# A change to a kernel

A Trainium2 kernel in raw Bass. Each change is traced through the code before it is run; then its result is given, and at the end why.

## The inputs

From the reference program:

~~~python
D_MODEL = 1024
BATCH = 1
SEQ = 1024
DEPTH = 2
N_MIXERS = 2
GRID_W = 64
N_MEM = 256
MEM_HEADS = 4
MEM_DH = 64
MEM_W = MEM_HEADS * MEM_DH
NA_HEADS = 12
NA_DH = 64
NA_W = NA_HEADS * NA_DH
WIN_H_MAX = 8
WIN_W = 16
ML_HEADS = 4
ML_DH = 192
ML_W = ML_HEADS * ML_DH
CONV_K = 5
CHUNK = 128
MIX_W = NA_W + MEM_W
N_EXPERTS = 16
N_GROUPS = 4
EXPERTS_PER_GROUP = N_EXPERTS // N_GROUPS
TOP_K = 2
D_EXPERT = 512
MOE_BLOCK = 128
ALPHA = (2 * DEPTH) ** 0.25
BETA = (8 * DEPTH) ** -0.25
LN_EPS = 1e-5
CHUNK_2 = 64
Q_BLOCK = 128
EPS = 1e-6
ROPE_THETA = 10000.0
RET_HEADS = 4
RET_HEAD_DIM = 64
RET_WIDTH = RET_HEADS * RET_HEAD_DIM
MLA_HEADS = 8
MLA_NOPE = 64
MLA_ROPE = 32
MLA_V = 64
MLA_WIDTH = MLA_HEADS * MLA_V
MLA_Q_RANK = 256
MLA_KV_RANK = 128
GLA_HEADS = 4
GLA_DK = 32
GLA_DV = 64
GLA_KWIDTH = GLA_HEADS * GLA_DK
GLA_WIDTH = GLA_HEADS * GLA_DV
GLA_GATE_RANK = 16
GLA_TAU = 16.0
MIX_WIDTH = RET_WIDTH + MLA_WIDTH + GLA_WIDTH
_drawn_inputs = setup_inputs
def setup_inputs(seed=0):
    out = dict(first_inputs(seed))
    for name, value in second_inputs(seed + 1).items():
        if name != "x":
            out[name + "_2"] = value
    return out
def setup_inputs(seed=0):
    import zlib
    import numpy as np
    out = dict(_drawn_inputs(seed))
    spreads = {}
    factors = {'mem_ln_g': 3.775,
     'mem_ln_b': 3.294,
     'na_rpb': 4.027,
     'ml_skip': 4.178,
     'norm_w_2': 6.975,
     'ada_b_2': 2.887,
     'mla_q_norm_2': 8.0,
     'w_uq_2': 2.735,
     'mla_kv_norm_2': 8.0,
     'gla_b_g2_2': 8.0,
     'gla_norm_2': 8.0,
     'final_norm_2': 2.885}
    for name, (base, spread) in spreads.items():
        noise = np.random.default_rng([zlib.crc32(name.encode()), seed]).standard_normal(out[name].shape)
        drawn = base * np.exp(spread * noise) if base else spread * noise
        out[name] = jnp.asarray(drawn.astype(out[name].dtype))
    for name, factor in factors.items():
        out[name] = (out[name] * factor).astype(out[name].dtype)
    return out
~~~

## The kernel

This version passes the check below. Parts that the changes do not touch are left out, as marked.

~~~python
from contextlib import contextmanager
import numpy as np
import concourse.bass as bass
from concourse import mybir
F32 = mybir.dt.float32
F32R = mybir.dt.float32r
I32 = mybir.dt.int32
U32 = mybir.dt.uint32
ALU = mybir.AluOpType
ACT = mybir.ActivationFunctionType
AX = mybir.AxisListType
P = 128
D = 1024
SEQ = 1024
TILES = SEQ // P
KT = D // P
BANK = 512
BANKS = 8
# ... lines 19 to 36 left out
KB = 1024
BASE = 16512
AT_X = 0
AT_XT = 32 * KB
AT_WORK = 64 * KB
# ... lines 42 to 44 left out
        self.io, self.mem = io, mem
# ... lines 46 to 55 left out
def stage(nc, *names, until_here=()):
    sems = [nc.alloc_semaphore(f"{n}_{nc.next_id()}") for n in names]
    with nc.Block() as block:
        yield block, dict(zip(names, sems))
    nc.clear_and_free_semaphores(sems + list(until_here))
    nc.all_engine_barrier()
# ... lines 62 to 64 left out
    def at(self, name, offset, shape, dtype=F32):
        self.n += 1
        size = int(np.prod(shape[1:])) * 4
        assert offset + size <= 207 * KB, (name, offset, size)
        return self.nc.alloc_sbuf_tensor_at(f"{name}_{self.n}", list(shape), dtype, offset=BASE + offset)
# ... lines 70 to 95 left out
    half = 32
# ... lines 97 to 111 left out
def copy_out(eng, dst, src, scale=None):
    if eng.engine == mybir.EngineType.Activation:
        return eng.activation(dst, src, ACT.Copy, scale=1.0 if scale is None else scale)
# ... lines 115 to 128 left out
def project(nc, core, chunks, slots, x, lows=None, highs=None, beside=None, front=None, ahead=0, modulation=None, prefetched=None):
# ... lines 130 to 138 left out
        loaded = [s["weights_loaded0"], s["weights_loaded1"]]
# ... lines 140 to 299 left out
        def _(act):
            if front:
                front.modulate(act, s)
            if split_x:
                for high, whole in zip(x.high, x.whole):
                    act.activation(high, whole, ACT.Copy).then_inc(s["x_high"], 1)
            if modulation:
                modulation.activate(act, s)
            empty(act, 1)
        if beside and beside.USES_POOL:
            @block.gpsimd
            def _(pool):
                beside.pool(pool, s)
# ... lines 313 to 315 left out
    core.const_table = core.mem.at("consts", AT_CONST, [P, CONST_COLS])
    core.const_end = AT_CONST + (CONST_COLS * 4 + 63) // 64 * 64
    at = 0
    core.c = {}
    for name, v in CONSTS.items():
        core.c[name] = core.const_table[:, at:at + v.shape[1]]
# ... lines 322 to 333 left out
        unit = 2.0 ** (e - bits + 1)
# ... lines 335 to 338 left out
    m, io = core.mem, core.io
    T = N_MEM // P
    W = AT_WORK
# ... lines 342 to 345 left out
    gain = m.at("mem_gain", W + 80 * KB, [P, KT])
    bias = m.at("mem_bias", W + 80 * KB + 64, [P, KT])
    stats = m.at("mem_stats", W + 81 * KB, [P, T, 2, 6])
    mv = m.at("mem_mv", W + 81 * KB + 128, [P, T, 2])
    rstd = m.at("mem_rstd", W + 81 * KB + 192, [P, T])
# ... lines 351 to 462 left out
            step = Steps(dve, s["steps"])
# ... lines 464 to 508 left out
        for half in range(SEQ // BANK):
# ... lines 510 to 521 left out
        self.core, self.first_job, self.last_job = core, 0, last_job
        m = core.mem
        self.turned = m.at("rpb_turned", AT_X + 20 * KB, [P, RPB_H, GRID_W])
# ... lines 525 to 566 left out
def neighbourhood(nc, core, qT, kT, v, v_odd, bias, mixT):
    m = core.mem
    units = [(r, pair) for pair in range(PAIRS) for rows in NA_GROUPS for r in rows]
    U = len(units)
    PER = 4
    KEYS = WIN_H * GRID_W
    NP = 4
# ... lines 574 to 627 left out
            def turn(u):
                pe.wait_ge(s["probs_ready"], u + 1)
                if u >= 2:
                    pe.wait_ge(s["turned_copied"], u - 1)
                for c in range(KEYS // P):
                    mm = pe.transpose(t_bank[u % 2][:, c * P:(c + 1) * P], probs[u % NP][:, c * P:(c + 1) * P], core.c["ident"])
                mm.then_inc(s["turned"], 1)
# ... lines 635 to 722 left out
def memory_attention(nc, core, qT, outT, base, weights, early):
    m = core.mem
    U = TILES
    NP = 3
    W = MEM_HEADS * N_MEM
# ... lines 728 to 739 left out
        def _(sp):
            for dst, view in weights.loads[0]:
                sp.dma_start(dst, view).then_inc(s["out_weights"], 16)
            sp.wait_ge(s["out_weights"], 16 * len(weights.loads[0]))
# ... lines 744 to 754 left out
            def turn(u):
                pe.wait_ge(s["exps_ready"], u + 1)
                for c in range(MEM_HEADS * CH):
                    if u >= 1 and c % 4 == 0:
                        pe.wait_ge(s["turned_copied"], 2 * (u - 1) + c // 4 + 1)
                    mm = pe.transpose(t_bank[c // 4][:, (c % 4) * P:(c % 4 + 1) * P], probs[:, u % NP, c * P:(c + 1) * P], core.c["ident"])
                    if c % 4 == 3:
                        mm.then_inc(s["turned"], 1)
# ... lines 763 to 826 left out
        def _(pool):
            for k in range(len(early.whole)):
                take_high(pool, early.high[k], early.whole[k]).then_inc(s["early_high"], 1)
                pool.wait_ge(s["early_high"], k + 1)
                leave_low(pool, early.low[k], early.whole[k], early.high[k]).then_inc(s["early_low"], 1)
# ... lines 832 to 846 left out
    scale = -(HEAD ** -0.5)
# ... lines 848 to 865 left out
    project(nc, core, chunks, slots, x, lows, highs, beside=BiasTable(core, before_last), ahead=2, modulation=core.modulations[0])
    bias = m.at("na_bias", AT_X, [P, 3, 2, RPB_H, GRID_W])
# ... lines 868 to 873 left out
    for half in range(2):
        raw = m.at("w_out", AT_WORK + (32 + 16 * half) * KB, [P, KT, BANK])
# ... lines 876 to 879 left out
    weights = OutWeights(loads, raws, lows, highs, False)
# ... lines 881 to 884 left out
def make_core(nc, io):
    core = Core(io, Memory(nc))
    core.psum = nc.alloc_psum_tensor("psum", [P, BANKS, BANK], F32)
    core.bank = [core.psum[:, i, :] for i in range(BANKS)]
    core.rpb_pad = nc.dram_tensor("rpb_pad", (NA_HEADS, RPB_H, 2 * GRID_W), F32, kind="Internal").ap()
    core.bias_rows = nc.dram_tensor("bias_rows", (PAIRS, P, RPB_H * GRID_W), F32, kind="Internal").ap()
    core.mod_gates = nc.dram_tensor("mod_gates", (DEPTH, D), F32, kind="Internal").ap()
    core.token_rows = nc.dram_tensor("token_rows", (SEQ, D), F32, kind="Internal").ap()
    core.expert_rows = nc.dram_tensor("expert_rows", (33 * P, D), F32, kind="Internal").ap()
    core.gate_rows = nc.dram_tensor("gate_rows", (P, 6, SEQ), F32, kind="Internal").ap()
    place_constants(core)
    core.mem_kT = core.mem.at("mem_kT", core.const_end, [P, 2, N_MEM])
    core.mem_v = core.mem.at("mem_v", core.const_end + 2 * KB, [P, N_MEM // P, MEM_W])
    core.const_end += 4 * KB
    core.router_w = core.mem.at("router_w", core.const_end + 9 * KB, [P, KT, 32])
    core.router_b = core.mem.at("router_b", core.const_end + 10 * KB, [P, N_EXPERTS])
    core.cos = core.mem.at("cos", core.const_end + 2 * KB, [P, TILES, 32])
    core.sin = core.mem.at("sin", core.const_end + 3 * KB, [P, TILES, 32])
    core.rstd = core.mem.at("rstd", core.const_end + 768, [P, TILES])
# ... lines 904 to 906 left out
TOP_K = 2
# ... lines 908 to 910 left out
class Modulation:
# ... lines 912 to 915 left out
    SUMS = 2
# ... lines 917 to 921 left out
        self.core, self.l, self.pace = core, l, pace
# ... lines 923 to 928 left out
        self.shift, self.scale = self.cols[:, 0:KT], self.cols[:, KT:2 * KT]
# ... lines 930 to 934 left out
        self.steps = 0
    def load(self, sp, s, c):
        io, l = self.core.io, self.l
# ... lines 938 to 960 left out
    def weigh(self, dve, s, n):
        if n == self.last + 4:
            self.finish(dve, s)
        for c in self.due.get(n, ()):
            self.weigh_chunk(dve, s, c)
# ... lines 966 to 995 left out
    def finish(self, dve, s):
        step = Steps(dve, s["mod_steps"])
        dve.wait_ge(s["ada_summed"], self.CHUNKS)
        dve.tensor_tensor(self.gate[:, :], self.gate_banks.rearrange("p b n -> p (b n)"), self.gate[:, :], ALU.add).then_inc(s["gate_ready"], 1)
        step.settle(dve.tensor_tensor(self.cols[:, :], self.col_bank, self.b_col[:, :], ALU.add))
        step.settle(dve.scalar_tensor_tensor(out=self.scale, in0=self.scale, scalar=1.0, in1=self.w_col[:, :], op0=ALU.add, op1=ALU.mult))
# ... lines 1002 to 1007 left out
    stats = m.at("ln_stats", top, [P, TILES, 2, 6])
    mv = m.at("ln_mv", top + 512, [P, TILES, 2])
    rstd = m.at("ln_rstd", top + 640, [P, TILES])
# ... lines 1011 to 1019 left out
        def _(sp):
            for t in range(TILES):
                sp.dma_start(x[:, t, :], source[t * P:(t + 1) * P, :]).then_inc(s[f"x_loaded{t}"], 16)
            for dst, view in weights.loads[1]:
                sp.dma_start(dst, view).then_inc(s["weights_loaded"], 16)
            sp.dma_start(g_rows[:, :], broadcast_rows(gain)).then_inc(s["vectors_loaded"], 16)
            sp.dma_start(b_rows[:, :], broadcast_rows(bias)).then_inc(s["vectors_loaded"], 16)
            for t in range(TILES):
                sp.wait_ge(s["rows_done"], t + 1)
                sp.dma_start(spill[t * P:(t + 1) * P, :], x[:, t, :]).then_inc(s["rows_stored"], 16)
            sp.wait_ge(s["rows_stored"], 16 * TILES)
# ... lines 1031 to 1066 left out
            summed = Steps(dve, s["summed"])
            measured = Steps(dve, s["measured"])
            inverted = Steps(dve, s["inverted"])
# ... lines 1070 to 1132 left out
    TILES = TILES // 2
# ... lines 1134 to 1136 left out
        self.gain, self.bias = core.io["ln_g"][layer, 1], core.io["ln_b"][layer, 1]
# ... lines 1138 to 1140 left out
        self.vectors_loaded = nc.alloc_semaphore(f"early_vectors_loaded_{layer}")
# ... lines 1142 to 1146 left out
class GatheredNorm:
    LAG = 2
# ... lines 1149 to 1151 left out
    def __init__(self, core, x, xT, picks, w, early, source, spill, following=None):
        m = core.mem
        top = core.const_end
        self.core, self.x, self.xT, self.picks, self.w, self.early = core, x, xT, picks, w, early
# ... lines 1156 to 1158 left out
        self.rstd = m.at("ln_rstd", top + 128, [P, TILES])
# ... lines 1160 to 1181 left out
        core, x, xT, diag, bufs, LAG = self.core, self.x, self.xT, self.diag, self.picks.bufs, self.LAG
        def turn(t):
            pe.wait_ge(s["rows_done"], t + 1)
            if t >= 2:
                pe.wait_ge(s["emptied"], t - 1)
            for k in range(KT):
                mm = pe.transpose(self.turn_banks(t)[:, k // 4, (k % 4) * P:(k % 4 + 1) * P], x[:, t, k * P:(k + 1) * P], core.c["ident"])
            mm.then_inc(s["turned"], 1)
# ... lines 1190 to 1205 left out
        core, x, xT, off, rstd, rms, LAG = self.core, self.x, self.xT, self.off, self.rstd, self.core.rstd, self.LAG
# ... lines 1207 to 1229 left out
        core, x, xT, w, LAG = self.core, self.x, self.xT, self.w, self.LAG
        total, off, rstd, junk, diag, rms, rms_junk = self.total, self.off, self.rstd, self.junk, self.diag, core.rstd, self.rms_junk
# ... lines 1232 to 1273 left out
def moe(nc, core, layer, x, xT, turned, following=None):
# ... lines 1275 to 1282 left out
    loaded = [[nc.alloc_semaphore(f"{part}_loaded{i}_{layer}") for part in ("gate", "up", "down")] for i in range(2)]
# ... lines 1284 to 1291 left out
        self.core, self.bufs, self.slots = core, bufs, slots
# ... lines 1293 to 1298 left out
def route(nc, core, x, xT, slots, wts, ids, bounds, parts, loaded):
# ... lines 1300 to 1329 left out
    raw = tmp([P, TOP_K, TILES])
# ... lines 1331 to 1342 left out
        def _(sp):
            load_expert(sp, parts, 0, loaded)
# ... lines 1345 to 1372 left out
        def _(act):
            act.activation(total[:, 0:1], core.c["ones"][:, 0:1], ACT.Sigmoid).then_inc(s["table_ready"], 1)
            for half in range(2):
                act.wait_ge(s["logits_ready"], half + 1)
                act.activation(partial[:, half * BANK:(half + 1) * BANK], b[3 + half][:, :], ACT.Copy).then_inc(s["logits_copied"], 1)
            act.wait_ge(s["logits_summed"], 1)
            act.activation(scores[:, :], b[0][:, 0:TE], ACT.Sigmoid).then_inc(s["scores_ready"], 1)
            act.wait_ge(s["ids_spread"], 1)
            act.activation(found[:, :], b[5][:, 0:P], ACT.Copy).then_inc(s["ids_copied"], 1)
        @block.vector
        def _(dve):
            step = Steps(dve, s["steps"])
# ... lines 1385 to 1417 left out
            step.settle(dve.tensor_tensor_scan(ends[:, :], core.c["ones"][:, 0:16], more[:, :], 0.0, ALU.add, ALU.add))
# ... lines 1419 to 1446 left out
def run_experts(nc, core, ids, bounds, parts, loaded, early, norm):
    m = core.mem
    W = parts[0]
# ... lines 1450 to 1460 left out
    PIECES = len(slices) // 3
# ... lines 1462 to 1492 left out
        def _(sp):
            for e in range(1, N_EXPERTS):
                if e == 1:
                    sp.wait_ge(s["rows_gathered"], 16)
                else:
                    sp.wait_ge(s["out_ready"], end_of(sp, e - 2) * 2 + 2)
                load_expert(sp, parts, e, loaded)
            sp.wait_ge(s["out_ready"], end_of(sp, N_EXPERTS - 2) * 2 + 2)
            early.load(sp)
            norm.sync(sp, s)
# ... lines 1503 to 1672 left out
ML_HEADS = 4
ML_DH = 192
ML_W = ML_HEADS * ML_DH
HF = ML_DH // 2
ML_TILES = ML_W // P
CONV_K = 5
DIRS = 2
STREAMS = DIRS * TILES * ML_HEADS
IEXP, CEXP, WEXP, FLOOR = range(4)
def stream(direction, chunk, head):
    return (direction * TILES + chunk) * ML_HEADS + head
def columns_of(vector):
    return vector.rearrange("(n p) -> p n", p=P)
# ... lines 1686 to 1708 left out
def ml_layer(nc, core, x, xT, rings, prefetched):
    m = core.mem
    W = AT_WORK
    slots, lows, highs = rings
    xmT = m.at("ml_xmT", W + 32 * KB, [P, ML_TILES, SEQ])
    xcT = m.at("ml_xcT", W + 64 * KB, [P, ML_TILES, SEQ])
# ... lines 1715 to 1727 left out
    jobs = [feature_jobs(0, 2, P, into(c)) for c in range(3)] + [feature_jobs(0, 2, P, keep_z(c)) for c in range(3)]
    jobs += [feature_jobs(0, 1, 16, keep_gates) + feature_jobs(16, 1, P, keep_qm(0)), feature_jobs(0, 1, P, keep_qm(1))]
    chunks = [(w[:, :, lo:hi], js) for (lo, hi), js in zip(ml_columns(core), jobs)]
    project(nc, core, chunks, slots, x_parts, lows, highs, beside=Conv(core, xmT, xcT, z_tiles), modulation=core.modulations[1], prefetched=prefetched)
    vals = m.at("ml_v", AT_XT, [P, TILES, ML_HEADS, ML_DH + 1])
    wq = HeadWeights(core)
# ... lines 1734 to 1740 stand in the diff
                 tiles_of(m.at("ml_xc_high", AT_XT, [P, ML_TILES, SEQ], F32R)) + tiles_of(m.at("ml_mem_high", W + 48 * KB, [P, 2, SEQ], F32R)))
    early = Halves(mix.whole[0:ML_TILES], mix.low[0:ML_TILES], mix.high[0:ML_TILES])
    loads, raws, lows, highs = [], [], [], []
    for half, at in enumerate((W, W + 96 * KB)):
        raw = m.at("ml_w_out", at, [P, KT, BANK])
        loads.append([(raw[:, :, :], rows_of(core.io["w_out"][1])[:, :, half * BANK:(half + 1) * BANK])])
        raws.append(tiles_of(raw))
# ... lines 1748 to 1750 left out
    weights = OutWeights(loads, raws, lows, highs, False)
    memory_attention(nc, core, qm, memT, W + 20 * KB, weights, early)
    return mix, weights
class Conv:
    USES_POOL, USES_TENSOR = False, False
# ... lines 1756 to 1759 left out
        self.core, self.xmT, self.xcT, self.z_tiles = core, xmT, xcT, z_tiles
        self.first_job = 18
        self.taps = core.mem.at("conv_w", core.const_end, [P, ML_TILES, CONV_K])
        self.bias = core.mem.at("conv_b", core.const_end + 256, [P, ML_TILES])
        self.added = 0
    def load(self, sp, s):
        io = self.core.io
        with sp.bass.allow_non_contiguous_dma(reason="a few weights a partition"):
# ... lines 1768 to 1790 left out
    def tile(self, dve, s, n):
        xmT, xcT, taps = self.xmT, self.xcT, self.taps
# ... lines 1793 to 1796 left out
        for j in others:
# ... lines 1798 to 1801 left out
            ins = dve.scalar_tensor_tensor(out=xcT[:, n, to], in0=xmT[:, n, of], scalar=taps[:, n, j:j + 1],
# ... lines 1803 to 1816 left out
def gates_and_values(nc, core, gatesT, wq, xmT, vals):
# ... lines 1818 to 1824 left out
    S = STREAMS
    H = S // 2
# ... lines 1827 to 1842 left out
    E = tile("exps", 4 * S)
# ... lines 1844 to 1852 left out
    with stage(nc, "weights_loaded", "weights_cleared", "values_ready", "values_copied", "loaded", "gates_turned", "steps", "exps", "abs_ready", "log_ready", "summands_ready", "sums_ready", "a_ready", "a_turned",
               "cummax_ready", "cummax_turned", "diag_ready", "peaks_ready", "exponents_ready", "exps_ready", "neg_ready", "neg_turned") as (block, s):
        @block.sync
        def _(sp):
            sp.dma_start(gb[:, :], broadcast_rows(core.io["ml_gate_b"][0].rearrange("g h -> (g h)"))).then_inc(s["loaded"], 16)
            wq.load(sp, s["weights_loaded"])
# ... lines 1859 to 1891 left out
        def _(act):
            act.wait_ge(s["abs_ready"], 1)
            act.activation(ab[:, :], ab[:, :], ACT.Exp, scale=-1.0).then_inc(s["exps"], 1)
            act.wait_ge(s["exps"], 1)
            act.activation(ab[:, :], ab[:, :], ACT.Ln, bias=c["ones"][:, 0:1]).then_inc(s["log_ready"], 1)
            for n, (h, t) in enumerate(pieces):
                act.wait_ge(s["values_ready"], n + 1)
                act.activation(vals[:, t, h, 0:ML_DH], bank[5 + n % v_banks][:, 0:ML_DH], ACT.Copy).then_inc(s["values_copied"], 1)
            act.wait_ge(s["exponents_ready"], 1)
            act.activation(E[:, :], E[:, :], ACT.Exp).then_inc(s["exps_ready"], 1)
        @block.vector
        def _(dve):
# ... lines 1904 to 1934 left out
            for n in range(TILES):
                for d in range(DIRS):
                    chunk = n if d == 0 else TILES - 1 - n
                    step.mark(dve.tensor_tensor(ul[:, col(d, chunk)], mc[:, col(d, chunk)], bank[3][:, col(d, chunk)], ALU.max))
                dve.wait_ge(s["steps"], step.n)
                if n < TILES - 1:
                    for d in range(DIRS):
                        chunk, after = (n, n + 1) if d == 0 else (TILES - 1 - n, TILES - 2 - n)
# ... lines 1943 to 1951 left out
            dve.tensor_tensor(E[:, FLOOR * S:(FLOOR + 1) * S], nu[:, :], b[:, :], ALU.subtract).then_inc(s["exponents_ready"], 1)
            dve.wait_ge(s["neg_turned"], 1)
            step.settle(dve.tensor_copy(nuT[:, :], bank[4][0:S, 0:P]))
        @block.gpsimd
        def _(pool):
            wq.clear(pool, s["weights_cleared"])
# ... lines 1958 to 1969 stand in the diff
        return self.order.index((kind, i))
    def two_earlier(self, kind, H, i):
        n = len(self.order) * H + self.at(kind, i) - 2
        if n < 0:
            return None
        H0, at = divmod(n, len(self.order))
        kind0, i0 = self.order[at]
        return kind0, self.count(kind0, H0, i0)
def heads(nc, core, xcT, wq, vals, table, hs):
    m = core.mem
    W = AT_WORK
    U = DIRS * TILES
    V = U - DIRS
    DV = ML_DH + 1
    qT = [m.at("ml_qT", W + at * KB, [HF, 2, SEQ]) for at in (32, 96)]
    kT = m.at("ml_kT", W + 40 * KB, [HF, 2, SEQ])
    keys = [m.at("ml_k", at, [P, TILES, ML_DH]) for at in (AT_XT + 25 * KB, W + 112 * KB)]
    decay = [m.at("r_decay", W + at * KB, [P, DIRS, TILES, P]) for at in (18, 104)]
    raw = m.at("r_raw", W + 26 * KB, [P, TILES, P])
    state = m.at("r_state", W + 48 * KB, [HF, DIRS, 2, 2, DV])
    kw = m.at("r_kw", W + 55 * KB, [P, 3, ML_DH])
# ... lines 1991 to 1996 stand in the diff
    items = HeadItems()
    def unit(h, u):
        n, d = divmod(u, DIRS)
        chunk = n if d == 0 else TILES - 1 - n
        return n, d, chunk, stream(d, chunk, h)
    def item_bank(kind, i):
        return bank[4 + items.at(kind, i) % 2]
# ... lines 2004 to 2012 stand in the diff
                earlier = items.two_earlier(kind, H, i)
                if earlier:
                    pe.wait_ge(emptied[earlier[0]], earlier[1])
                dst = item_bank(kind, i)
                if kind == "qk":
                    a, n, cols, _ = qk_of(H, i)
                    for j, f in pieces_of(H):
                        mm = pe.matmul(dst[0:HF, :], wq.of(a, H, j)[:, n * HF:(n + 1) * HF], xcT[:, f, cols], start=(j == 0), stop=(j == 1))
                    mm.then_inc(s["qk_ready"], 1)
                if kind == "keys":
# ... lines 2023 to 2026 left out
                    mm.then_inc(s["keys_ready"], 1)
# ... lines 2028 to 2031 left out
                                       start=True, stop=True)
                    mm.then_inc(s["spread_ready"], 1)
                if kind == "raw":
                    pe.wait_ge(s["qk_copied"], 8 * H + 8)
                    for chunk in range(4 * i, 4 * i + 4):
                        q = slice(chunk * P, (chunk + 1) * P)
# ... lines 2038 to 2043 stand in the diff
                for u in range(U):
                    n, d, chunk, j = unit(h, u)
                    q = slice(chunk * P, (chunk + 1) * P)
                    if u < DIRS:
                        pe.wait_ge(s["probs_ready"], DIRS * h + u + 1)
                    if U * h + u >= 2:
                        pe.wait_ge(s["num_ready"], U * h + u - 1)
                    pe.matmul(bank[u % 2][:, 0:DV], decay[h % 2][:, d, chunk, :], vals[:, chunk, h, :], start=True, stop=True).then_inc(s["intra_ready"], 1)
                    if u < V:
                        at = V * h + u
                        pe.wait_ge(s["kw_ready"], at + 1)
                        if at >= 2:
                            pe.wait_ge(s["state_ready"], at - 1)
# ... lines 2057 to 2059 left out
                        mm.then_inc(s["update_ready"], 1)
                    if u >= DIRS:
                        at = V * h + u - DIRS
                        pe.wait_ge(s["state_ready"], at + 1)
                        if at >= 2:
                            pe.wait_ge(s["carried_ready"], at - 1)
# ... lines 2066 to 2074 stand in the diff
                src = item_bank(kind, i)
                if kind == "qk":
                    a, n, cols, dst = qk_of(H, i)
                    act.wait_ge(s["qk_ready"], items.count("qk", H, i))
                    act.activation(dst[:, n, cols], src[0:HF, :], ACT.Copy, scale=k_scale if a else 1.0).then_inc(s["qk_copied"], 1)
                if kind == "keys":
                    act.wait_ge(s["keys_ready"], items.count("keys", H, i))
                    act.activation(keys[H % 2][:, 2 * i:2 * i + 2, :].rearrange("p t e -> p (t e)"), src[:, 0:2 * ML_DH], ACT.Copy,
                                   scale=k_scale).then_inc(s["keys_copied"], 1)
                if kind == "raw":
                    act.wait_ge(s["raw_ready"], items.count("raw", H, i))
# ... lines 2086 to 2102 stand in the diff
                    if i < V:
                        n, d, chunk, j = unit(h, i)
                        at = V * h + i
                        if at >= 3:
                            act.wait_ge(s["update_ready"], at - 2)
                        act.activation(kw[:, at % 3, :], keys[h % 2][:, chunk, :], ACT.Copy,
                                       scale=E[:, WEXP * S + j:WEXP * S + j + 1]).then_inc(s["kw_ready"], 1)
                    u = i - 1
                    if u >= DIRS:
                        n, d, chunk, j = unit(h, u)
                        act.wait_ge(s["inter_ready"], V * h + u - DIRS + 1)
# ... lines 2114 to 2124 stand in the diff
                dve.wait_ge(s["spread_ready"], items.count("spread", H, i))
                hidden = c["neg_future"] if i < 2 else c["neg_past"]
                dve.tensor_tensor(decay[H % 2][:, i // 2, 4 * (i % 2):4 * (i % 2) + 4, :], item_bank("spread", i).rearrange("p (c q) -> p c q", c=4),
                                  hidden.unsqueeze(1).to_broadcast([P, 4, P]), ALU.add).then_inc(s["masked"], 1)
            def weigh(H, d):
# ... lines 2130 to 2139 stand in the diff
                    n, d, chunk, j = unit(h, u)
                    if u < V:
                        at = V * h + u
                        dve.wait_ge(s["update_ready"], at + 1)
                        update = bank[6 + u % 2][0:HF, :].rearrange("p (k e) -> p k e", k=2)[:, :, 0:DV]
                        if u < DIRS:
                            if h:
                                dve.wait_ge(s["inter_ready"], V * h)
                            dve.tensor_copy(state[:, d, 1, :, :], update).then_inc(s["state_ready"], 1)
                        else:
                            dve.wait_ge(s["state_ready"], at - 1)
# ... lines 2151 to 2168 left out
                    den_step.settle(dve.reciprocal(den[:, u:u + 1], den[:, u:u + 1]))
                    if n < TILES // 2:
                        ins = dve.tensor_scalar(hs[:, chunk, h, :], num[:, u % 2, 0:ML_DH], den[:, u:u + 1], None, ALU.mult)
                    else:
                        first_u = 2 * (TILES - 1 - n) + (1 - d)
                        dve.wait_ge(s["h_ready"], U * h + first_u + 1)
# ... lines 2175 to 2252 stand in the diff
ROPE = 32
MLA_QK = NOPE + ROPE
MLA_W = 512
Q_RANK = 256
KV_RANK = 128
GLA_DK = 32
# ... lines 2259 to 2272 left out
class ModulatedFront:
# ... lines 2274 to 2283 left out
    def turn(self, pe, s):
        for n in range(2 * KT):
            half, k = divmod(n, KT)
            if k == 0:
                pe.wait_ge(s["scaled_dve"], 2 * half + 2)
                pe.wait_ge(s["scaled_act"], 2 * half + 2)
            if half:
                self.modulated(pe, s, k)
            for i in range(4):
                mm = pe.transpose(self.core.bank[k][:, i * P:(i + 1) * P], self.rows[:, 4 * half + i, k * P:(k + 1) * P], self.core.c["ident"])
            mm.then_inc(s["rows_turned"], 1)
# ... lines 2295 to 2313 left out
    def modulate(self, act, s):
        self.scale_rows(act, s, 0)
        self.scale_rows(act, s, 1)
        for n in range(2 * KT):
            half, k = divmod(n, KT)
            if half or k not in self.BY_DVE:
                act.wait_ge(s["rows_turned"], n + 1)
                act.activation(self.whole[:, half, k, :], self.core.bank[k], ACT.Identity, scale=self.mod.scale[:, k:k + 1],
                               bias=self.mod.shift[:, k:k + 1]).then_inc(s["whole_act"], 1)
# ... lines 2323 to 2344 left out
class EarlyMixers:
    USES_POOL, USES_TENSOR, BANKS = True, True, 4
# ... lines 2347 to 2399 left out
    def turn(self, pe, s, u):
        pe.wait_ge(s["rotation_steps"], 6 * (u + 1))
        pe.wait_ge(s["probs_ready"], u)
        for k in range(4):
            mm = pe.transpose(self.core.bank[4][:, k * P:(k + 1) * P], self.qk[:, u, k * P:(k + 1) * P], self.core.c["ident"])
        mm.then_inc(s["turned"], 1)
    def raw(self, pe, s, u):
# ... lines 2407 to 2481 left out
    def decay(self, dve, s, u):
# ... lines 2483 to 2492 left out
        elif u < TILES - 1:
            dve.wait_ge(s["state_ready"], u)
            for pair in range(2):
                ins = dve.scalar_tensor_tensor(out=state[:, u % 2, pair, :], in0=state[:, (u - 1) % 2, pair, :], scalar=c["ret_carry"][:, pair:pair + 1],
# ... lines 2497 to 2616 left out
def linear_and_latent(nc, core, gates, gv, mix, weights, m1, gate, Qn, Qr, knT, krT, V):
    m = core.mem
    X, W = AT_X, AT_WORK
# ... lines 2620 to 2641 left out
    def order(n):
        return sum(on_act(i) == on_act(n) for i in range(n + 1))
    def chunk(n):
# ... lines 2645 to 2654 left out
        def _(sp):
            weights.load(sp, s["uq_loaded"], s["kv_loaded"])
# ... lines 2657 to 2861 left out
class LatentGroups:
    KEEP = 3
    LAG = 2
# ... lines 2865 to 2897 left out
def latent_attention(nc, core, Qn, Qr, knT, krT, V, gate, mixT):
    m = core.mem
    X, W = AT_X, AT_WORK
    c = core.c
    PAIRS_ = MLA_HEADS // 2
    U = PAIRS_ * TILES
# ... lines 2904 to 2907 left out
    NP = len(probs)
# ... lines 2909 to 3080 left out
            def weigh(p, half):
                cols = slice(half * BANK, (half + 1) * BANK)
                dve.wait_ge(s["values_ready"], 2 * p + half + 1)
                if (p, half) != (0, 0):
                    emptied(dve, ("inv", p, 0) if half else ("inv", p - 1, 1))
                dve.tensor_tensor(tmp[:, :], o_bank, gate[:, p, cols], ALU.mult).then_inc(s["weighed"], 1)
                dve.wait_ge(s["weighed"], 2 * p + half + 1)
                dve.wait_ge(s["groups_ready"], G.number["inv", p, half] + 1)
                dve.tensor_tensor(mixT[:, p, cols], tmp[:, :], t_bank(("inv", p, half)), ALU.mult).then_inc(s["emptied_dve"], 1)
# ... lines 3090 to 3193 left out
class OutPlan:
    ORDER = (2, 3, 4, 5, 0, 1, 6, 7)
    PIECES = ((2, 3), (3, 4), (4, 6), (0, 2), (6, 8))
# ... lines 3197 to 3333 left out
            def finish(t):
                dve.wait_ge(s["root_ready"], t + 1)
                dve.reciprocal(rms[:, t:t + 1], rms[:, t:t + 1]).then_inc(s["rms_ready"], 1)
                dve.wait_ge(s["rms_ready"], t + 1)
                dve.scalar_tensor_tensor(out=x[:, t, :], in0=x[:, t, :], scalar=rms[:, t:t + 1], in1=g_rows[:, :],
                                         op0=ALU.mult, op1=ALU.mult).then_inc(s["scaled"], 1)
# ... lines 3340 to 3371 left out
def first_block(nc, core):
# ... lines 3373 to 3378 left out
    fetched = nc.alloc_semaphore("ml_first_weights")
# ... lines 3380 to 3409 left out
~~~

## The check

Each version is built for the chip and then run in the instruction-level simulator with its race detector on. The run must end, and the outputs must be finite and agree with the reference within bounds. A version can fail by a data race, a semaphore race, a deadlock, NaN or inf, wrong values, a read of memory that it has not written, or a refusal by the build. The simulator fills memory that was never written with NaN and refuses most reads of bytes that still belong to an earlier tile.

## Change 1, to the kernel above

~~~diff
--- before.py
+++ after.py
@@ -1734,7 +1734,6 @@
     hs = m.at("ml_hs", AT_X, [P, TILES, ML_HEADS, ML_DH])
     table = gates_and_values(nc, core, gatesT, wq, xmT, vals)
     heads(nc, core, xcT, wq, vals, table, hs)
-    head_norm(nc, core, hs, xcT)
     memT = m.at("ml_memT", W + 40 * KB, [P, 2, SEQ])
     mix = Halves(tiles_of(xcT) + tiles_of(memT),
                  tiles_of(m.at("ml_xc_low", W + 64 * KB, [P, ML_TILES, SEQ], F32R)) + tiles_of(m.at("ml_mem_low", W + 40 * KB, [P, 2, SEQ], F32R)),
@@ -1958,12 +1957,14 @@
     return GateTable(a, E, nuT)
 class HeadItems:
     def __init__(self):
-        self.order = [("qk", j) for j in range(8)]
-        for m in range(4):
-            self.order += [("keys", m), ("spread", m)]
-        self.order += [("raw", 0), ("raw", 1)]
         self.per_head = {"qk": 8, "keys": 4, "spread": 4, "raw": 2}
-        self.steps = [[("qk", u)] for u in range(8)] + [[("keys", m), ("spread", m)] for m in range(4)] + [[("raw", 0)], [("raw", 1)], [], []]
+        qk, keys, spread, raw = [[(kind, i) for i in range(n)] for kind, n in self.per_head.items()]
+        self.steps = [[qk[0], spread[0]], [qk[1]], [qk[2], spread[1]], [qk[3]], [qk[4], spread[2]], [qk[5]], [qk[6], spread[3]], [qk[7]],
+                      [keys[0]], [raw[0]], [raw[1]], [keys[1]], [keys[2]], [keys[3]], [], []]
+        self.order = [item for step in self.steps for item in step]
+        self.mask_at = {1: 0, 3: 1, 5: 2, 7: 3}
+        self.weigh_at = {12: 0, 14: 1}
+        self.exponents_at = {4 + n: (2 * n, 2 * n + 1) for n in range(DIRS * TILES // 2)}
     def count(self, kind, H, i):
         return self.per_head[kind] * H + i + 1
     def at(self, kind, i):
@@ -1991,6 +1992,21 @@
     carried = m.at("r_carried", W + 58 * KB, [P, 2, DV])
     num = m.at("r_num", W + 60 * KB, [P, 2, DV])
     den = m.at("r_den", W + 62 * KB, [P, U])
+    stats = m.at("hn_stats", W + 30 * KB, [P, ML_HEADS, TILES, 6])
+    mv = m.at("hn_mv", W + 30 * KB + 768, [P, ML_HEADS, TILES, 2])
+    rstd = m.at("hn_rstd", W + 31 * KB, [P, ML_HEADS, TILES])
+    gain = m.at("hn_gain", W + 31 * KB + 128, [P, ML_TILES])
+    skip = m.at("hn_skip", W + 31 * KB + 192, [P, ML_TILES])
+    spare = m.at("hn_spare", W + 31 * KB + 256, [P, 1])
+    zT = m.at("hn_z", W, [P, ML_TILES, SEQ])
+    scaled = m.at("hn_scaled", W + 40 * KB, [P, 2, SEQ])
+    LAST = ML_HEADS - 1
+    EARLY_TILES = 4
+    TURN_AT = {4: 0, 5: 1, 7: 2, 8: 3, 10: 4, 11: 5, 12: 6, 13: 7}
+    NORM_AT = {6: (0, 1), 8: (2, 3), 9: (4, 5), 10: (6, 7)}
+    SILU_AT = {3 + f: f for f in range(ML_TILES)}
+    SKIP_AT = {9: 4, 10: 5}
+    late_units = [(4, 0), (5, 0), (4, 1), (5, 1)]
     bank, c, E = core.bank, core.c, table.E
     S = STREAMS
     k_scale = ML_DH ** -0.5
@@ -2004,9 +2020,26 @@
     def qk_of(H, j):
         a, n, half = j // 4, j // 2 % 2, j % 2
         return a, n, slice(half * BANK, (half + 1) * BANK), (kT if a else qT[H % 2])
+    def features(t, f):
+        return hs[:, t].rearrange("p h d -> p (h d)")[:, f * P:(f + 1) * P]
+    def last_head_of(f):
+        return ((f + 1) * P - 1) // ML_DH
     with stage(nc, "qk_ready", "qk_copied", "keys_ready", "keys_copied", "spread_ready", "masked", "raw_ready", "raw_copied", "decayed", "probs_ready",
-               "kw_ready", "intra_ready", "update_ready", "inter_ready", "carried_ready", "num_ready", "den_steps", "state_ready", "h_ready") as (block, s):
+               "kw_ready", "intra_ready", "update_ready", "inter_ready", "carried_ready", "num_ready", "den_steps", "state_ready", "h_ready",
+               "vectors_loaded", "z_loaded", "stats_ready", "variances_ready", "deviations_ready", "inverted", "normed", "turned", "scaled", "silu_done", "skipped",
+               "pool_steps", "summed", "added", "gated") as (block, s):
         emptied = {"qk": s["qk_copied"], "keys": s["keys_copied"], "spread": s["masked"], "raw": s["raw_copied"]}
+        @block.sync
+        def _(sp):
+            with nc.allow_non_contiguous_dma(reason="a few weights a partition"):
+                sp.dma_start(gain[:, :], columns_of(core.io["ml_norm_g"][0])).then_inc(s["vectors_loaded"], 16)
+                sp.dma_start(skip[:, :], columns_of(core.io["ml_skip"][0])).then_inc(s["vectors_loaded"], 16)
+            sp.wait_ge(s["keys_ready"], 4 * ML_HEADS)
+            sp.dma_start(zT[:, 0:EARLY_TILES, :], core.gate_rows[:, 0:EARLY_TILES, :]).then_inc(s["z_loaded"], 16)
+            sp.wait_ge(s["intra_ready"], U * LAST)
+            sp.dma_start(zT[:, EARLY_TILES:, :], core.gate_rows[:, EARLY_TILES:, :]).then_inc(s["z_loaded"], 16)
+            sp.wait_ge(s["z_loaded"], 32)
+            sp.wait_ge(s["vectors_loaded"], 32)
         @block.tensor
         def _(pe):
             def prepare(H, kind, i):
@@ -2038,6 +2071,11 @@
                         for k in range(2):
                             mm = pe.matmul(dst[:, (chunk % 4) * P:(chunk % 4 + 1) * P], kT[:, k, q], qT[H % 2][:, k, q], start=(k == 0), stop=(k == 1))
                     mm.then_inc(s["raw_ready"], 1)
+            def turn(dst, f, half):
+                pe.wait_ge(s["normed"], TILES * last_head_of(f) + 4 * half + 4)
+                for k in range(4):
+                    mm = pe.transpose(dst[:, k * P:(k + 1) * P], features(4 * half + k, f), c["ident"])
+                mm.then_inc(s["turned"], 1)
             for kind, i in items.order:
                 prepare(0, kind, i)
             for h in range(ML_HEADS):
@@ -2066,9 +2104,19 @@
                         for k in range(2):
                             mm = pe.matmul(bank[2 + u % 2][:, 0:DV], qT[h % 2][:, k, q], state[:, d, n % 2, k, :], start=(k == 0), stop=(k == 1))
                         mm.then_inc(s["inter_ready"], 1)
-                    if h + 1 < ML_HEADS:
+                    if h < LAST:
                         for kind, i in items.steps[u]:
                             prepare(h + 1, kind, i)
+                    elif u in TURN_AT:
+                        k = TURN_AT[u]
+                        pe.wait_ge(s["keys_copied"], 4 * ML_HEADS)
+                        if k >= 2:
+                            pe.wait_ge(s["scaled"], k - 1)
+                        turn(bank[4 + k % 2], *divmod(k, 2))
+            pe.wait_ge(s["scaled"], 2 * EARLY_TILES)
+            pe.wait_ge(s["state_ready"], V * ML_HEADS)
+            for n, (f, half) in enumerate(late_units):
+                turn(bank[4 + n], f, half)
         @block.scalar
         def _(act):
             def copy_item(H, kind, i):
@@ -2086,17 +2134,43 @@
                     if H:
                         act.wait_ge(s["probs_ready"], DIRS * H)
                     act.activation(raw[:, 4 * i:4 * i + 4, :].rearrange("p c q -> p (c q)"), src, ACT.Copy).then_inc(s["raw_copied"], 1)
-            def exponents(H, d):
-                for chunk in range(TILES):
+            def exponents(H, u):
+                for n in items.exponents_at[u]:
+                    d, chunk = divmod(n, TILES)
                     if chunk % 4 == 0:
                         act.wait_ge(s["masked"], 4 * H + 2 * d + chunk // 4 + 1)
                     j = stream(d, chunk, H)
                     ins = act.activation(decay[H % 2][:, d, chunk, :], decay[H % 2][:, d, chunk, :], ACT.Exp, bias=table.a[:, j:j + 1])
-                ins.then_inc(s["decayed"], 1)
-            for kind, i in items.order:
-                copy_item(0, kind, i)
-            for d in range(DIRS):
-                exponents(0, d)
+                    if chunk == TILES - 1:
+                        ins.then_inc(s["decayed"], 1)
+            def prepare(H, u):
+                for kind, k in items.steps[u]:
+                    copy_item(H, kind, k)
+                if u in items.exponents_at:
+                    exponents(H, u)
+            def root(h):
+                act.wait_ge(s["variances_ready"], TILES * (h + 1))
+                act.activation(rstd[:, h, :], mv[:, h, :, 1], ACT.Sqrt, bias=c["eps_ln"]).then_inc(s["deviations_ready"], 1)
+            def finish(u):
+                if u in SILU_AT:
+                    f = SILU_AT[u]
+                    act.wait_ge(s["z_loaded"], 16 if f < EARLY_TILES else 32)
+                    act.activation(zT[:, f, :], zT[:, f, :], ACT.Silu).then_inc(s["silu_done"], 1)
+                if u in TURN_AT:
+                    k = TURN_AT[u]
+                    f, half = divmod(k, 2)
+                    act.wait_ge(s["vectors_loaded"], 32)
+                    act.wait_ge(s["turned"], k + 1)
+                    if f >= 2:
+                        act.wait_ge(s["summed"], f - 1)
+                    act.activation(scaled[:, f % 2, half * BANK:(half + 1) * BANK], bank[4 + k % 2], ACT.Copy, scale=gain[:, f:f + 1]).then_inc(s["scaled"], 1)
+                if u in SKIP_AT:
+                    f = SKIP_AT[u]
+                    act.activation(xcT[:, f, :], xcT[:, f, :], ACT.Copy, scale=skip[:, f:f + 1]).then_inc(s["skipped"], 1)
+                if u == U - 2:
+                    act.activation(spare[:, :], c["ones"][:, 0:1], ACT.Sqrt)
+            for u in range(U):
+                prepare(0, u)
             for h in range(ML_HEADS):
                 act.wait_ge(s["keys_copied"], 4 * h + 4)
                 for i in range(U + 1):
@@ -2114,11 +2188,14 @@
                         act.wait_ge(s["num_ready"], U * h + u - 1)
                         act.activation(carried[:, u % 2, :], bank[2 + u % 2][:, 0:DV], ACT.Copy,
                                        scale=E[:, IEXP * S + j:IEXP * S + j + 1]).then_inc(s["carried_ready"], 1)
-                    if u >= 0 and h + 1 < ML_HEADS:
-                        for kind, k in items.steps[u]:
-                            copy_item(h + 1, kind, k)
-                        if u in (12, 13):
-                            exponents(h + 1, u - 12)
+                    if u == DIRS and h:
+                        root(h - 1)
+                    if u >= 0:
+                        if h < LAST:
+                            prepare(h + 1, u)
+                        else:
+                            finish(u)
+            root(LAST)
         @block.vector
         def _(dve):
             def mask(H, i):
@@ -2130,10 +2207,32 @@
                 dve.wait_ge(s["raw_copied"], 2 * H + 2)
                 dve.wait_ge(s["decayed"], DIRS * H + d + 1)
                 dve.tensor_tensor(decay[H % 2][:, d, :, :], decay[H % 2][:, d, :, :], raw[:, :, :], ALU.mult).then_inc(s["probs_ready"], 1)
-            for i in range(4):
-                mask(0, i)
-            for d in range(DIRS):
-                weigh(0, d)
+            def prepare(H, u):
+                if u in items.mask_at:
+                    mask(H, items.mask_at[u])
+                if u in items.weigh_at:
+                    weigh(H, items.weigh_at[u])
+            def statistics(g):
+                h, u = divmod(g, U)
+                if g >= 0 and u >= TILES:
+                    chunk = unit(h, u)[2]
+                    dve.wait_ge(s["h_ready"], g + 1)
+                    dve.bn_stats(stats[:, h, chunk, :], hs[:, chunk, h, :]).then_inc(s["stats_ready"], 1)
+            def variance(g):
+                h, u = divmod(g, U)
+                if g >= 0 and u >= TILES:
+                    chunk = unit(h, u)[2]
+                    dve.wait_ge(s["stats_ready"], TILES * h + u - TILES + 1)
+                    dve.bn_aggr(mv[:, h, chunk, :], stats[:, h, chunk, :]).then_inc(s["variances_ready"], 1)
+            def invert(h):
+                dve.wait_ge(s["deviations_ready"], h + 1)
+                dve.reciprocal(rstd[:, h, :], rstd[:, h, :]).then_inc(s["inverted"], 1)
+            def normalise(h, ts):
+                dve.wait_ge(s["inverted"], h + 1)
+                for t in ts:
+                    dve.tensor_scalar(hs[:, t, h, :], hs[:, t, h, :], mv[:, h, t, 0:1], rstd[:, h, t:t + 1], ALU.subtract, ALU.mult).then_inc(s["normed"], 1)
+            for u in range(U):
+                prepare(0, u)
             den_step = Steps(dve, s["den_steps"])
             for h in range(ML_HEADS):
                 for u in range(U):
@@ -2175,78 +2274,44 @@
                         ins = dve.scalar_tensor_tensor(out=hs[:, chunk, h, :], in0=num[:, u % 2, 0:ML_DH], scalar=den[:, u:u + 1],
                                                        in1=hs[:, chunk, h, :], op0=ALU.mult, op1=ALU.add)
                     ins.then_inc(s["h_ready"], 1)
-                    if h + 1 < ML_HEADS:
-                        if 8 <= u < 12:
-                            mask(h + 1, u - 8)
-                        if u >= 14:
-                            weigh(h + 1, u - 14)
-def head_norm(nc, core, hs, xcT):
-    m = core.mem
-    W = AT_WORK
-    R = TILES * ML_HEADS
-    stats = m.at("hn_stats", W, [P, R, 6])
-    mv = m.at("hn_mv", W + 1 * KB, [P, R, 2])
-    rstd = m.at("hn_rstd", W + 2 * KB, [P, R])
-    gain = m.at("hn_gain", W + 3 * KB, [P, ML_TILES])
-    skip = m.at("hn_skip", W + 4 * KB, [P, ML_TILES])
-    zT = m.at("hn_z", AT_XT, [P, ML_TILES, SEQ])
-    bank = core.bank
-    with stage(nc, "loaded", "gates_loaded", "stats_ready", "variances_ready", "deviations_ready", "inverted", "tile_normed", "turned", "skipped",
-               "silu_done", "added", "gated") as (block, s):
-        @block.sync
-        def _(sp):
-            with nc.allow_non_contiguous_dma(reason="a few weights a partition"):
-                sp.dma_start(gain[:, :], columns_of(core.io["ml_norm_g"][0])).then_inc(s["loaded"], 16)
-                sp.dma_start(skip[:, :], columns_of(core.io["ml_skip"][0])).then_inc(s["loaded"], 16)
-            sp.dma_start(zT[:, :, :], core.gate_rows[:, :, :]).then_inc(s["gates_loaded"], 16)
-        @block.tensor
-        def _(pe):
-            pe.wait_ge(s["tile_normed"], TILES)
-            for n in range(2 * ML_TILES):
-                f, half = divmod(n, 2)
-                if n >= BANKS:
-                    pe.wait_ge(s["added"], n - BANKS + 1)
-                for k in range(4):
-                    mm = pe.transpose(bank[n % BANKS][:, k * P:(k + 1) * P],
-                                      hs[:, 4 * half + k].rearrange("p h d -> p (h d)")[:, f * P:(f + 1) * P], core.c["ident"])
-                mm.then_inc(s["turned"], 1)
-        @block.scalar
-        def _(act):
-            act.wait_ge(s["gates_loaded"], 16)
-            for f in range(ML_TILES):
-                act.activation(zT[:, f, :], zT[:, f, :], ACT.Silu).then_inc(s["silu_done"], 1)
-            act.wait_ge(s["variances_ready"], R)
-            act.activation(rstd[:, :], mv[:, :, 1], ACT.Sqrt, bias=core.c["eps_ln"]).then_inc(s["deviations_ready"], 1)
-            act.wait_ge(s["loaded"], 32)
-            for f in range(ML_TILES):
-                act.activation(xcT[:, f, :], xcT[:, f, :], ACT.Copy, scale=skip[:, f:f + 1]).then_inc(s["skipped"], 1)
-        @block.vector
-        def _(dve):
-            for r in range(R):
-                dve.bn_stats(stats[:, r, :], hs[:, r // ML_HEADS, r % ML_HEADS, :]).then_inc(s["stats_ready"], 1)
-            for r in range(R):
-                dve.wait_ge(s["stats_ready"], r + 1)
-                dve.bn_aggr(mv[:, r, :], stats[:, r, :]).then_inc(s["variances_ready"], 1)
-            dve.wait_ge(s["deviations_ready"], 1)
-            dve.reciprocal(rstd[:, :], rstd[:, :]).then_inc(s["inverted"], 1)
-            dve.wait_ge(s["inverted"], 1)
-            for t in range(TILES):
-                for h in range(ML_HEADS):
-                    r = t * ML_HEADS + h
-                    ins = dve.tensor_scalar(hs[:, t, h, :], hs[:, t, h, :], mv[:, r, 0:1], rstd[:, r:r + 1], ALU.subtract, ALU.mult)
-                ins.then_inc(s["tile_normed"], 1)
-            dve.wait_ge(s["loaded"], 32)
+                    g = U * h + u
+                    statistics(g - 1)
+                    variance(g - 2)
+                    if h and u == 4:
+                        invert(h - 1)
+                    if h and u in NORM_AT:
+                        normalise(h - 1, NORM_AT[u])
+                    if h < LAST:
+                        prepare(h + 1, u)
+            statistics(U * ML_HEADS - 1)
+            variance(U * ML_HEADS - 2)
+            variance(U * ML_HEADS - 1)
+            invert(LAST)
+            normalise(LAST, range(TILES))
+            dve.wait_ge(s["skipped"], 2)
+            for n, (f, half) in enumerate(late_units):
+                q = slice(half * BANK, (half + 1) * BANK)
+                dve.wait_ge(s["turned"], 2 * EARLY_TILES + n + 1)
+                dve.scalar_tensor_tensor(out=xcT[:, f, q], in0=bank[4 + n], scalar=gain[:, f:f + 1], in1=xcT[:, f, q], op0=ALU.mult, op1=ALU.add).then_inc(s["added"], 1)
             dve.wait_ge(s["silu_done"], ML_TILES)
-            for n in range(2 * ML_TILES):
-                f, half = divmod(n, 2)
-                q = slice(half * BANK, (half + 1) * BANK)
-                dve.wait_ge(s["turned"], n + 1)
-                dve.wait_ge(s["skipped"], f + 1)
-                dve.scalar_tensor_tensor(out=xcT[:, f, q], in0=bank[n % BANKS], scalar=gain[:, f:f + 1], in1=xcT[:, f, q],
-                                         op0=ALU.mult, op1=ALU.add).then_inc(s["added"], 1)
-                if half == 1:
-                    dve.wait_ge(s["added"], n + 1)
-                    dve.tensor_tensor(xcT[:, f, :], xcT[:, f, :], zT[:, f, :], ALU.mult).then_inc(s["gated"], 1)
+            dve.wait_ge(s["added"], 4)
+            dve.tensor_tensor(xcT[:, 5, :], xcT[:, 5, :], zT[:, 5, :], ALU.mult).then_inc(s["gated"], 1)
+        @block.gpsimd
+        def _(pool):
+            pool.wait_ge(s["vectors_loaded"], 32)
+            pool.wait_ge(s["keys_ready"], 4 * ML_HEADS)
+            for f in range(EARLY_TILES):
+                x = xcT[:, f, :]
+                pool.tensor_tensor(x, x, skip[:, f:f + 1].to_broadcast([P, SEQ]), ALU.mult).then_inc(s["pool_steps"], 1)
+                pool.wait_ge(s["pool_steps"], f + 1)
+                pool.wait_ge(s["scaled"], 2 * f + 2)
+                pool.tensor_tensor(x, x, scaled[:, f % 2, :], ALU.add).then_inc(s["summed"], 1)
+                pool.wait_ge(s["summed"], f + 1)
+                pool.wait_ge(s["silu_done"], f + 1)
+                pool.tensor_tensor(x, x, zT[:, f, :], ALU.mult).then_inc(s["gated"], 1)
+            pool.wait_ge(s["silu_done"], EARLY_TILES + 1)
+            pool.wait_ge(s["added"], 3)
+            pool.tensor_tensor(xcT[:, 4, :], xcT[:, 4, :], zT[:, 4, :], ALU.mult).then_inc(s["gated"], 1)
 RET_W = 256
 MLA_HEADS = 8
 NOPE = 64
~~~

### Trace

**Step 1. The hunks, in order.**
- `ml_layer`: the call of `head_norm` goes.
- `HeadItems`: new `steps`, with `order` flattened from it, plus `mask_at`, `weigh_at` and `exponents_at`.
- `heads` buffers: `stats`, `mv`, `rstd`, `gain`, `skip`, `spare` at W+30..32 KB; `zT` at W; `scaled` at W+40 KB; the last-head tables.
- Stage names: fifteen semaphores more, and a sync block that loads `gain`, `skip` and `zT` in two parts, both parts on `z_loaded`.
- PE: `turn` in banks 4 and 5 during the last head, then four late turns in banks 4..7.
- ACT: split `exponents`, `root`, and `finish` (silu, scaled copy, skip).
- DVE: masks and weighs moved; statistics, variance, invert, normalise; late adds and one gate.
- Pool: skip, add and gate for tiles 0..3, and the gate for tile 4.
- `head_norm` is removed.

**Step 2. Item order and banks.** The flattened order is qk0, s0, qk1, qk2, s1, qk3, qk4, s2, qk5, qk6, s3, qk7, keys0, raw0, raw1, keys1, keys2, keys3: 18 items. 18 is even, so `4 + at % 2` alternates across heads too. Item 3 (qk2) waits for `masked` of spread 0. PE does this at step 2, DVE masks at u=1. Item 12 (keys0, step 8) waits for the fourth mask, at DVE u=7, whose inputs PE issued before. In the prelude DVE reaches each mask directly. No cycle appears.

**Step 3. Exponents and weighing.** `exponents_at` is {4:(0,1) … 11:(14,15)}. Chunk 4 of d=0 falls at u=6 and needs `masked` 4H+2, given at u=3. Direction 1 starts at u=8 and needs 4H+3, given at u=5; its second half at u=10 needs 4H+4, given at u=7. `decayed` rises at u=7 and u=11, before `weigh_at` 12 and 14. Raw copies come at steps 9 and 10, and `raw_copied` 2H+2 precedes the weigh at 12. Raw waits `qk_copied` 8H+8, which ACT gives at step 7. Ordered.

**Step 4. Are reused buffers free?** Mask of head h+1 at u=1 writes `decay[(h+1)%2]`, last read by PE in head h-1. `spread_ready` for that item comes from PE after those matmuls, and MATMULs complete in program order. `kT` is rewritten after a `qk_ready` that follows the old raw matmuls. `scaled` (W+40..48 KB) overlays `kT`; ACT first writes it after `turned` 1, which PE gives after the last raw matmul. The same buffer needs tile f-2 consumed: `summed` f-1 does that.

**Step 5. Where does `zT` land?** It spans W..W+24 KB. Tiles 0..3 take W..W+16 KB, tiles 4 and 5 W+16..W+24 KB. `decay[0]` is W+18..26 KB, read by heads 0 and 2; `intra_ready` 48 means head 2 is through, and head 3 uses `decay[1]`. What lies in W..W+18 KB is in left-out lines, most likely `wq`; its uses in the printed items end at `keys_ready` 16. `stats` takes 768 bytes and `mv` 256, filling exactly 1 KB; `rstd` takes 128, then `gain` and `skip` follow. Nothing printed overlaps.

**Step 6. The counts of `z_loaded`.** The sync queue runs:
`sp.wait_ge(s["keys_ready"], 4 * ML_HEADS)`, first DMA `.then_inc(s["z_loaded"], 16)`, `sp.wait_ge(s["intra_ready"], U * LAST)`, second DMA `.then_inc(s["z_loaded"], 16)`.
ACT waits `16 if f < EARLY_TILES else 32`. Does anything make the first DMA complete before the second is issued? `keys_ready` 16 comes at head 2, u=13. `intra_ready` 48 comes at head 2, u=15, two units later, from PE, which never looks at `z_loaded`. ACT's first look is in `finish(3)` of head 3. No instruction stands between the two DMAs that waits for `z_loaded` 16. The first moves 128 × 16 KB = 2 MiB, so both are also likely to be in flight in practice.

**Step 7. Can the wait for 16 be met by the wrong increments?** The Trainium skill, on why a DMA increments by 16, says that each participating engine posts its own +1 and that two in-flight DMAs on one semaphore can satisfy a count before the earlier one has landed; it asks for one semaphore per in-flight slot. With 15 engines done for part one and one for part two, the value is 16 while part one is incomplete. Its account of completion order also rules out trusting the common SP queue. `act.activation(zT[:, f, :], …Silu)` for f=0..3 then reads bytes whose write is not ordered with it. The wait for 32 is sound, since it is the total. `vectors_loaded` also has two DMAs, but every wait on it is for 32. The printed `x_loaded{t}` in the norm stage gives each separately awaited load its own semaphore, so passing code there offers no contrary precedent.

**Step 8. Last-head turns.** `last_head_of` gives 0,1,1,2,3,3. Waits on `normed`: k=0: 4, k=1: 8, k=2: 12, k=6: 20, k=7: 24. Head 2 gives 17..24 at DVE u=6, 8, 9, 10; PE asks at u=12 and 13. Turn k waits `scaled` k-1, which empties the same bank. Bank 4 and 5's last items are covered by `keys_copied` 16. Late turns use banks 6 and 7 after `state_ready` 56 and `scaled` 8. No deadlock.

**Step 9. Statistics.** `variance(g-2)` follows `statistics` by a unit; the tail runs statistics(63), variance(62), variance(63). That makes 32 variances before `root(LAST)`. `root(h-1)` at u=2 needs 8h, given at DVE u=1; `invert` at u=4 follows. `normalise` writes after the semaphore chain through ACT.

**Step 10. Pool and the ends.** All Pool operands are SBUF; the broadcast `skip` is an input only. The multiply is followed by `pool_steps`, the add by `summed`. `xcT` is rewritten after `keys_ready` 16. ACT's skip of tiles 4 and 5 follows its own wait of `vectors_loaded` 32; DVE gets `gain` ordered through `skipped` 2. Tile 4's Pool gate waits `silu_done` 5 and `added` 3, which covers both halves (n=0 and 2). `gated` is raised by two engines but nobody waits on it.

**Step 11. Weighing.** The arithmetic, banks and progress appear sound. The one fault is the partial wait on `z_loaded`: two unordered DMAs can jointly reach 16. It is a semaphore race first, and the possible stale read of `zT` follows from it. A race detector that tracks which increments can meet a wait is expected to stop here, whatever the simulated timing.

Verdict before the run: it fails with a semaphore race (chance of passing: 7 in 100).

### Result

The version failed with a semaphore race.

~~~text
SemaphoreRace: Activation (I-16495) waits for semaphore $141 z_loaded_15046 >= 16, which can be met by SP (I-15066) (incremented it to 16) and also by SP (I-15068) (incremented it to 32): on hardware the wait may pass after either.
~~~

## Trying a fix

Steps 6 and 7 found it. Activation (I-16495) waits for `z_loaded` 16; SP (I-15066), the first part of `zT`, and SP (I-15068), the second, can both meet it. Part two must be issued after part one completes. `vectors_loaded` is only awaited at its total.

~~~diff
--- before.py
+++ after.py
@@ -2038,4 +2038,5 @@
             sp.dma_start(zT[:, 0:EARLY_TILES, :], core.gate_rows[:, 0:EARLY_TILES, :]).then_inc(s["z_loaded"], 16)
             sp.wait_ge(s["intra_ready"], U * LAST)
+            sp.wait_ge(s["z_loaded"], 16)
             sp.dma_start(zT[:, EARLY_TILES:, :], core.gate_rows[:, EARLY_TILES:, :]).then_inc(s["z_loaded"], 16)
             sp.wait_ge(s["z_loaded"], 32)
~~~

With the added wait, every increment of the second DMA is ordered after all 16 of the first, so ACT's wait for 16 can only be met by the first part, and 32 remains the total. The first DMA depends only on `keys_ready`, so the queue gains no cycle. The remaining risk is a second fault hidden behind this stop, in the last head's reuse of banks 4 to 7 or in left-out addresses; the trace found none. Chance of passing: 88 in 100.

The patched version passed the check.

The pass confirms that the added wait closes the race and that no second fault was hidden behind it in the simulator; the patched version was not run on a chip. The patch cures the fault: the second load is issued only after the first has landed. It gives up any overlap of the two loads. A semaphore for each part, with ACT's waits changed to match, would keep that overlap, so the try's sentence that part two "must be issued after part one completes" is too strict: that holds for this patch, not for every cure.

## Why change 1 failed

A wait for a partial count is sound when the increments that it does not count are ordered after it or after those that it counts. That is a settled rule of the check; that a DMA's 16 is posted engine by engine comes from the Trainium skill's DMA page. Here part two's increments were ordered neither after ACT's wait for 16 nor after part one's increments. Before the change, `head_norm` loaded `zT` with a single DMA on `gates_loaded`, so its wait for 16 was for the total. A chip could be harmed: the skill page reports this kind of stale read on trn2, and nothing printed says how probable it is here.

The trace in hindsight. The verdict before the run was right, and steps 6 and 7 decided it. One remark in step 6 is unsupported: "both are also likely to be in flight in practice". Between `keys_ready` 16 at head 2, u=13, and `intra_ready` 48 at u=15, PE must finish unit 14 and reach the first matmul of unit 15, with waits on `num_ready`, `state_ready` and `carried_ready` on the way. Nothing printed times that stretch against the 2 MiB load. Step 5 rested on left-out lines for what lies in W..W+18 KB, which it took to be `wq`. The patched version's pass shows that those overlays, the bank turns and the counts meet no objection in the simulator; it does not show what the left-out lines place there.

To carry over. When two DMAs raise one semaphore and a consumer waits for the first one's count, check that the second is issued after the consumer's wait or after the first one's increments have arrived, by a wait on the issuing queue or by a chain of other waits. Otherwise give each DMA its own semaphore.
